# A change to a kernel

A Trainium2 kernel in Tile. Each change is traced through the code before it is run; then its result is given, and at the end why.

## The inputs

From the reference program:

~~~python
D_MODEL = 2048
BATCH = 1
SEQ = 512
DEPTH = 2
D_FOURIER = D_MODEL // 2
FOURIER_GROUPS = 8
FOURIER_GROUP_DIM = D_FOURIER // FOURIER_GROUPS
V_HEAD_DIM = 128
D_ATTN = D_MODEL // 2
N_HEADS = D_ATTN // V_HEAD_DIM
QK_NOPE_DIM = 128
QK_ROPE_DIM = 64
QK_HEAD_DIM = QK_NOPE_DIM + QK_ROPE_DIM
Q_LORA_RANK = D_MODEL // 4
KV_LORA_RANK = D_MODEL // 8
D_MIX = D_FOURIER + D_ATTN
IN_SPLITS = (D_FOURIER, D_FOURIER, Q_LORA_RANK, KV_LORA_RANK, QK_ROPE_DIM, D_ATTN)
D_IN = sum(IN_SPLITS)
ROPE_THETA = 10000.0
Q_BLOCK = 128
NORM_EPS = 1e-6
DEEPNORM_ALPHA = (2 * DEPTH) ** 0.25
DEEPNORM_BETA = (8 * DEPTH) ** -0.25
kernel_name = "hybrid_fnet_mla_deepnorm_adaln"
_drawn_inputs = setup_inputs
def setup_inputs(seed: int = 0) -> dict:
    key = jax.random.key(seed)
    ks = jax.random.split(key, 16)
    f32 = jnp.float32
    x = jax.random.normal(ks[0], (BATCH, SEQ, D_MODEL), f32)
    c = jax.random.normal(ks[1], (BATCH, D_MODEL), f32)
    offs = jax.random.randint(ks[2], (BATCH, 1), 0, SEQ, dtype=jnp.int32)
    positions = (jnp.arange(SEQ, dtype=jnp.int32)[None, :] + offs).astype(jnp.int32)
    w_ada = jax.random.normal(ks[3], (DEPTH, D_MODEL, 3 * D_MODEL), f32) * D_MODEL ** -0.5
    b_ada = 0.02 * jax.random.normal(ks[4], (DEPTH, 3 * D_MODEL), f32)
    w_in = jax.random.normal(ks[5], (DEPTH, D_MODEL, D_IN), f32) * D_MODEL ** -0.5
    q_norm = 1.0 + 0.02 * jax.random.normal(ks[6], (DEPTH, Q_LORA_RANK), f32)
    w_q_b = jax.random.normal(ks[7], (DEPTH, Q_LORA_RANK, N_HEADS * QK_HEAD_DIM), f32) * Q_LORA_RANK ** -0.5
    kv_norm = 1.0 + 0.02 * jax.random.normal(ks[8], (DEPTH, KV_LORA_RANK), f32)
    w_kv_b = jax.random.normal(ks[9], (DEPTH, KV_LORA_RANK, N_HEADS * (QK_NOPE_DIM + V_HEAD_DIM)), f32) * KV_LORA_RANK ** -0.5
    w_fmix = jax.random.normal(ks[10], (DEPTH, FOURIER_GROUPS, FOURIER_GROUP_DIM, FOURIER_GROUP_DIM), f32) * FOURIER_GROUP_DIM ** -0.5
    w_out = jax.random.normal(ks[11], (DEPTH, D_MIX, D_MODEL), f32) * (D_MIX ** -0.5 * DEEPNORM_BETA)
    ln_g = 1.0 + 0.02 * jax.random.normal(ks[12], (DEPTH, D_MODEL), f32)
    ln_b = 0.02 * jax.random.normal(ks[13], (DEPTH, D_MODEL), f32)
    return {"x": x, "c": c, "positions": positions, "w_ada": w_ada, "b_ada": b_ada,
            "w_in": w_in, "q_norm": q_norm, "w_q_b": w_q_b, "kv_norm": kv_norm,
            "w_kv_b": w_kv_b, "w_fmix": w_fmix, "w_out": w_out, "ln_g": ln_g, "ln_b": ln_b}
def setup_inputs(seed=0):
    import zlib
    import numpy as np
    out = dict(_drawn_inputs(seed))
    spreads = {}
    factors = {'b_ada': 7.037, 'q_norm': 8.0, 'w_q_b': 4.681, 'kv_norm': 8.0}
    for name, (base, spread) in spreads.items():
        noise = np.random.default_rng([zlib.crc32(name.encode()), seed]).standard_normal(out[name].shape)
        drawn = base * np.exp(spread * noise) if base else spread * noise
        out[name] = __import__('jax').numpy.asarray(drawn.astype(out[name].dtype))
    for name, factor in factors.items():
        out[name] = (out[name] * factor).astype(out[name].dtype)
    return out
~~~

## The kernel

This version passes the check below. Parts that the changes do not touch are left out, as marked.

~~~python
import math
from contextlib import ExitStack
import concourse.bass as bass
import concourse.tile as tile
from concourse import mybir
from concourse.masks import make_identity
from concourse._compat import with_exitstack
F32 = mybir.dt.float32
F32R = mybir.dt.float32r
I32 = mybir.dt.int32
AF = mybir.ActivationFunctionType
ALU = mybir.AluOpType
AX = mybir.AxisListType
PSUM = bass.MemoryType.PSUM
DRAM = bass.MemoryType.DRAM
P = 128
S = 512
D = 2048
NT = S // P
NK = D // P
H = 8
G = 8
DEPTH = 2
DIN = 3904
U0, Z0, CQ0, CKV0, ZA0 = 0, 1024, 2048, 2560, 2880
# ... lines 26 to 33 left out
class Unit:
    def __init__(self, load, conv):
        self.load_fn, self.conv_fn = load, conv
        self.raw = self.out = None
    def load(self):
        if self.raw is None:
            self.raw = self.load_fn()
    def conv(self):
        if self.out is None:
            self.load()
            self.out = self.conv_fn(self.raw)
class Stream:
# ... lines 46 to 51 stand in the diff
        self.start(1)
        self.pos += 1
        return self.units[self.pos - 1].out
    def start(self, extra=0):
        i, n = self.pos, len(self.units) if self.limit is None else self.limit
        for j in range(i, min(n, i + extra + self.ac)):
            self.units[j].conv()
        for j in range(i, min(n, i + extra + self.ar)):
            self.units[j].load()
@with_exitstack
def trunk_kernel(ctx: ExitStack, tc: tile.TileContext, x, c, positions, w_ada, b_ada, w_in, q_norm,
                 w_q_b, kv_norm, w_kv_b, w_fmix, w_out, ln_g, ln_b, dft, chan, invf, odds, out):
# ... lines 64 to 73 stand in the diff
    wrp = ctx.enter_context(tc.tile_pool(name="wrp", bufs=3))
    acp = ctx.enter_context(tc.tile_pool(name="acp", bufs=2))
    bp = ctx.enter_context(tc.tile_pool(name="bp", bufs=35))
    adp = ctx.enter_context(tc.tile_pool(name="adp", bufs=6))
    t2p = ctx.enter_context(tc.tile_pool(name="t2p", bufs=9))
    smp = ctx.enter_context(tc.tile_pool(name="smp", bufs=4))
    psa = ctx.enter_context(tc.tile_pool(name="psa", bufs=4, space=PSUM))
    psm = ctx.enter_context(tc.tile_pool(name="psm", bufs=4, space=PSUM))
    drp = ctx.enter_context(tc.tile_pool(name="drp", bufs=1, space=DRAM))
    uid = [0]
    def nm(s):
        uid[0] += 1
        return f"{s}{uid[0]}"
    def big(shape, dt=F32R):
        return bp.tile(shape, dt, tag="b", name=nm("b"))
    def wraw(shape):
        return wrp.tile(shape, F32, tag="wr", name=nm("wr"))
    def t2(shape, dt=F32):
        return t2p.tile(shape, dt, tag="t2", name=nm("t2"))
    def sm(n, tag):
        return smp.tile([P, n], F32, tag=tag, name=nm(tag), bufs=4 if tag in ('mx', 'ssum') else 2)
    def pa():
        return psa.tile([P, 512], F32, tag="pa", name=nm("pa"))
    def pm():
        return psm.tile([P, 512], F32, tag="pm", name=nm("pm"))
    def f(ap):
        return ap.bitcast(F32)
    def split(hi, lo, src):
        A.copy(hi, src)
        V.tensor_tensor(lo, src, f(hi), op=ALU.subtract)
    def mm3(o, lh, ll, rh, rl, first, last):
        PE.matmul(o, lh, rh, start=first, stop=False)
        PE.matmul(o, lh, rl, start=False, stop=False)
        PE.matmul(o, ll, rh, start=False, stop=last)
# ... lines 108 to 118 left out
    for tb in range(NT):
# ... lines 120 to 125 left out
    ident = const.tile([P, P], F32, name="ident")
    make_identity(nc, ident)
    odd = const.tile([1, 258], F32R, name="odd")
    GP.dma_start(odd, odds)
    identr = const.tile([P, P], F32R, name="identr")
    V.tensor_copy(identr, ident)
    mhalf = const.tile([P, 4], F32, name="mhalf")
    V.memset(mhalf, -0.5)
    cact = const.tile([P, NK], F32, name="cact")
    A.activation(cact, ct, AF.Silu)
    def rsqrt_eps(dst, src, n, tag, mul=1.0):
        t = sm(n, tag + "_v")
        V.tensor_scalar(t, src, mul, EPS, op0=ALU.mult, op1=ALU.add)
        GP.tensor_tensor(dst, t, mhalf[:, :n], op=ALU.pow)
    pv = pm()
    PE.transpose(out=pv[:, :108], in_=vec, identity=ident[:108, :108])
    vecT = const.tile([P, 108], F32, name="vecT")
    V.tensor_copy(vecT, pv[:, :108])
# ... lines 144 to 150 stand in the diff
        w, o = sum(n for _, n in pieces), 0
        if l == 0 and pieces[0][0] < SZ[0] * P:
            t = big([P, nr, w], F32)
        else:
            t = adp.tile([P, nr, w], F32, tag="ada", name=nm("ada"))
        for c0, n in pieces:
            (GP if l == 1 and c0 >= 32 * P else SP).dma_start(t[:, :, o:o + n],
                         w_ada[l].rearrange("(p r) c -> p r c", p=P)[:, r:r + nr, c0:c0 + n])
            o += n
        return t
    def ada_finish(l, red, c0, n, parts):
        m, b = (t.rearrange("p (a k) -> p a k", k=16)[:, c0 // 16:c0 // 16 + parts, c0 % 16:c0 % 16 + n]
                for t in (modT[l], vecT[:, 48 * l:48 * l + 48]))
# ... lines 164 to 173 left out
    def ada(l, pieces, cols, tiles=None):
# ... lines 175 to 177 left out
        acc = acp.tile([P, 1024], F32, tag="acc", name=nm("acc"))[:, :two * w].rearrange("p (a n) -> p a n", a=two)
# ... lines 179 to 209 left out
    def finish_late(steps=None):
        for e in list(late):
            if steps is not None:
                e[0] -= steps
            if steps is None or e[0] <= 0:
                late.remove(e)
                e[1]()
# ... lines 217 to 225 left out
        for k0, nk in STEPS[1:]:
# ... lines 227 to 229 left out
        for l, lo, hi in ((0, 32, 48), (1, 0, 32), (1, 32, 48)):
# ... lines 231 to 234 left out
    bg = background()
    stop = [False]
    credit = [0.0]
    def bg_step(n):
        finish_late(1)
        credit[0] += n
        while credit[0] >= 0.999:
            credit[0] -= 1.0
            if not stop[0]:
                stop[0] = next(bg, False)
# ... lines 245 to 247 left out
        rstd = sm(1, tag + "_rstd")
# ... lines 249 to 252 left out
    def normalise(t, sums=None):
        nmr, nmean = sm(1, 'nmr'), sm(1, 'nmean')
        if sums is not None:
            acc, rstd = sm(2, 'lnacc'), sm(1, 'ln_rstd')
            def junk():
                return adp.tile([P, 1024], F32, tag="ada", name=nm("junk"))
            V.tensor_scalar(nmean, sums[:, 0:1], sums[:, 1:2], -1.0 / D, op0=ALU.add, op1=ALU.mult)
            for j in range(2):
                A.activation(junk(), t[j], AF.Square, bias=nmean, accum_out=acc[:, j:j + 1])
            var = sm(1, 'var')
            V.tensor_scalar(var, acc[:, 0:1], acc[:, 1:2], None, op0=ALU.add)
            rsqrt_eps(rstd, var, 1, 'ln', 1.0 / D)
        else:
            stats = bns()
            for j in range(4):
                V.bn_stats(stats[:, j], t[j // 2][:, (j % 2) * 512:(j % 2) * 512 + 512])
            mv, rstd = ln_stats(stats, 'ln')
            V.tensor_scalar(nmean, mv[:, 0:1], -1.0, None, op0=ALU.mult)
        V.tensor_tensor(nmr, nmean, rstd, op=ALU.mult)
        for j in range(2):
            A.activation(t[j], t[j], AF.Identity, scale=rstd, bias=nmr)
    def transposed(xh, k):
        ps = pm()
        for tb in range(NT):
# ... lines 277 to 279 left out
    def make_h(l, src, k):
        t = t2([P, S])
        A.activation(t, src, AF.Identity, scale=modT[l][:, 16 + k:17 + k], bias=modT[l][:, k:k + 1])
        hk = big([P, 2, S])
        split(hk[:, 0], hk[:, 1], t)
        return hk
    for tb in range(NT):
        normalise(xt[tb])
    def dense(src, row0, col0, n, nr=2):
        def load():
            t = wraw([P, nr, n])
            SP.dma_start(t, src[row0:row0 + nr * P, col0:col0 + n].rearrange("(r p) c -> p r c", p=P))
            return t
        def conv(t):
            h, l = big([P, nr, n]), big([P, nr, n])
# ... lines 295 to 300 stand in the diff
        return vecT[:, 104 + 2 * l + i:105 + 2 * l + i]
    def scaled(hi, lo, src, g):
        A.activation(hi, src, AF.Copy, scale=g)
        V.scalar_tensor_tensor(out=lo, in0=src, scalar=g, in1=f(hi), op0=ALU.mult, op1=ALU.subtract)
    def wq_unit(l, h0, nh, off, n):
        def load():
            t = wraw([P, 4, nh, n])
            for k in range(4):
                SP.dma_start(t[:, k], w_q_b[l, k * P:(k + 1) * P, :].rearrange(
                    "p (h c) -> p h c", c=192)[:, h0:h0 + nh, off:off + n])
            return t.rearrange("p k h c -> p k (h c)")
        def conv(t):
            s = [big([P, 2, 2, nh * n]) for _ in range(2)]
            for k in range(4):
                scaled(s[k // 2][:, 0, k % 2], s[k // 2][:, 1, k % 2], t[:, k], gcol(l, k))
            return lambda a, k: s[k // 2][:, a, k % 2]
        return Unit(load, conv)
    def wkv_unit(l, h0):
        def load():
            t = wraw([P, 2, 512])
            SP.dma_start(t, w_kv_b[l, :, h0 * 256:h0 * 256 + 512].rearrange("(k p) c -> p k c", p=P))
            return t
        def conv(t):
            s = [big([P, 2, 512]) for _ in range(2)]
            for k in range(2):
                scaled(s[k][:, 0], s[k][:, 1], t[:, k], kcol(l, k))
            return lambda a, k: s[k][:, a].rearrange("p (h s c) -> p h s c", h=2, s=2)
        return Unit(load, conv)
    st = Stream(4, 2)
    ends = []
    CQ, CKV, UA, UB = (CQ0, 512), (CKV0, 320), (U0, 512), (U0 + 512, 512)
    ZF = [(Z0, 512), (Z0 + 512, 512)]
    ZA = [(ZA0, 512), (ZA0 + 512, 512)]
    FIRST = [UA, UB, CQ, CKV] + ZF + ZA
    LAST = [UA, CQ, CKV, UB] + ZF + ZA
    def add_groups(src, groups):
        for c0, n in groups:
            for k2 in range(8):
                st.add(dense(src, k2 * 256, c0, n))
    for l in range(DEPTH):
        if l == 0:
            for k0, nk in STEPS:
                for g in FIRST if k0 + nk < NK else LAST:
                    for i, (k, n) in enumerate(pairs(k0, nk)):
                        if k0 + nk == NK and g == ZA[1] and i in (0, 4 // RN0):
# ... lines 346 to 352 stand in the diff
                st.add(dense(w_in[l], k2 * 256, *ZA[1]))
        for h0 in range(0, H, 2):
            st.add(wkv_unit(l, h0))
            st.add(wq_unit(l, h0, 2, 0, 128))
        add_groups(w_out[l], [(c0, 512) for c0 in range(0, D, 512)])
        ends.append(len(st.units))
    def tm_half(banks, w, act, k0, n, first, last, tbs=range(NT)):
        wh, wl = w
        nr = wh.shape[1]
        for tb in tbs:
            ts = slice(tb * P, (tb + 1) * P)
            for i in range(nr):
                a = act[k0 + i]
                mm3(banks[tb][:, :n], a[:, 0, ts], a[:, 1, ts], wh[:, i], wl[:, i],
                    first and i == 0, last and i == nr - 1)
    def fm_half(banks, w, act, k0, first, last):
        wh, wl = w
        nr = wh.shape[1]
        for j in range(4):
            js = slice(j * P, (j + 1) * P)
            for i in range(nr):
                a = act[k0 + i]
                mm3(banks[j], wh[:, i, js], wl[:, i, js], a[:, 0], a[:, 1],
                    first and i == 0, last and i == nr - 1)
    def fourier_weights(l):
        cw, dt = [[None, None], [None, None]], []
        cc = big([P, 2, P], F32)
        GP.dma_start(cc, chan.rearrange("a p c -> p a c"))
        wf = big([P, G, P], F32)
        SP.dma_start(wf, w_fmix[l].rearrange("g m d -> m g d"))
        for hf in range(2):
            for a in range(2):
                ps = pm()
                PE.matmul(ps, cc[:, a], wf[:, hf * 4:hf * 4 + 4].rearrange("p g d -> p (g d)"),
                          start=True, stop=True)
                t = big([P, 2, 512])
                split(t[:, 0], t[:, 1], ps)
                cw[a][hf] = t
        for k in range(2):
            t = big([P, 2, S])
            for a in range(2):
# ... lines 394 to 399 stand in the diff
        sin_t = const.tile([P, NT, 32], F32, name="sin_t")
        cos_t = const.tile([P, NT, 32], F32, name="cos_t")
        ang = t2([P, NT, 32])
        V.tensor_tensor(ang, posf.unsqueeze(2).broadcast_to([P, NT, 32]),
                        invt.unsqueeze(1).broadcast_to([P, NT, 32]), op=ALU.mult)
        turns = t2([P, NT, 32])
        V.tensor_scalar(turns, ang, 1.0 / TWO_PI, MAGIC, op0=ALU.mult, op1=ALU.add)
        V.tensor_scalar(turns, turns, MAGIC, None, op0=ALU.subtract)
        for part_ in (C1, C2, C3):
            V.scalar_tensor_tensor(out=ang, in0=turns, scalar=-part_, in1=ang, op0=ALU.mult, op1=ALU.add)
        V.tensor_scalar(ang, ang, 3.1415925, -3.1415925, op0=ALU.min, op1=ALU.max)
        A.activation(sin_t, ang, AF.Sin)
        A.activation(cos_t, ang, AF.Sin, scale=0.5)
        V.tensor_tensor(cos_t, cos_t, cos_t, op=ALU.mult)
# ... lines 414 to 419 left out
                t = adp.tile([P, 2, S], F32, tag="ada", name=nm("xT"))
# ... lines 421 to 427 left out
    tiles0 = ada_tiles(0, pieces0)
    st.units[0].conv()
    st.units[1].load()
    make_xT(2, XE)
    for _ in ada(0, pieces0, cols0, tiles0):
        pass
    st.units[1].conv()
    finish_late()
    h = [None] * NK
    for k in range(SZ[0]):
# ... lines 438 to 489 stand in the diff
        yf = []
        def fourier(ug, u):
            for j in range(4):
                js = slice(j * P, (j + 1) * P)
                ps, pt = pm(), pm()
                for k in range(2):
                    mm3(ps[:, 0:258], u[k][:, 0, js], u[k][:, 1, js], dt[k][:, 0, 0:258], dt[k][:, 1, 0:258],
                        k == 0, False)
                for a in range(2):
                    PE.matmul(ps[:, 0:258], u[2][0:1, a, js], odd, start=False, stop=a == 1)
                for k in range(2):
                    mm3(pt[:, 0:256], u[2 + k][:, 0, js], u[2 + k][:, 1, js], dt[k][:, 0, 256:512],
                        dt[k][:, 1, 256:512], k == 0, k == 1)
                at = big([P, 2, S])
# ... lines 504 to 510 left out
                pp, pq = pm(), pm()
                mm3(pp[:, 0:258], cwt[:, 0, js], cwt[:, 1, js], at[:, 0, 0:258], at[:, 1, 0:258], True, True)
                mm3(pq[:, 0:256], swt[:, 0, js], swt[:, 1, js], at[:, 0, 256:512], at[:, 1, 256:512], True, True)
                ev = t2([P, 258])
                A.copy(ev, pp[:, 0:258])
                V.tensor_tensor(y[:, 1:256], ev[:, 1:256], pq[:, 1:256], op=ALU.subtract)
                V.tensor_tensor(y[:, 257:512], ev[:, 1:256], pq[:, 1:256], op=ALU.add)
                V.tensor_copy(y[:, 0:257:256], ev[:, 0:257:256])
                yield
        def folded(src):
            u = [None] * 4
            for k in range(2):
                b, e, o = t2([P, S]), t2([P, S]), t2([P, S])
                A.copy(b, src[k + 2])
                V.tensor_tensor(e, src[k], b, op=ALU.add)
                V.tensor_tensor(o, src[k], b, op=ALU.subtract)
                for i, v in ((k, e), (k + 2, o)):
# ... lines 528 to 535 stand in the diff
        def gate_f(zg, zs):
            for j in range(4):
                y = yf[zg * 2 + j // 2][:, j % 2]
                V.tensor_tensor(y, y, zs[j], op=ALU.mult)
        def silu(banks, dst=None):
            zs = [t2([P, S]) if dst is None else dst[j] for j in range(4)]
            for j in range(4):
                A.activation(zs[j], banks[j], AF.Silu)
            return zs
        def latent(src, n, nt):
            if l == 0:
# ... lines 547 to 563 stand in the diff
            for tb in range(NT):
                PE.transpose(out=ps[:, tb * P:(tb + 1) * P], in_=p[tb][:, k * P:(k + 1) * P], identity=ident)
            t = big([P, 2, S])
            split(t[:, 0], t[:, 1], ps)
            return t
        def rotary_key(p):
            kr = t2([P, NT, 64])
            krt = t2([P, NT, 32])
            for tb in range(NT):
                x1, x2 = p[tb][:, 256:288], p[tb][:, 288:320]
                V.tensor_tensor(kr[:, tb, 0:32], x1, cos_t[:, tb], op=ALU.mult)
                V.tensor_tensor(krt[:, tb], x2, sin_t[:, tb], op=ALU.mult)
                V.tensor_tensor(kr[:, tb, 0:32], kr[:, tb, 0:32], krt[:, tb], op=ALU.subtract)
                V.tensor_tensor(kr[:, tb, 32:64], x2, cos_t[:, tb], op=ALU.mult)
# ... lines 578 to 584 stand in the diff
        def transposed_key(kb):
            t = big([P, 2, S])
            for a in range(2):
                ps = pm()
                for tb in range(NT):
                    PE.transpose(out=ps[:, tb * P:(tb + 1) * P].bitcast(F32R),
                                 in_=kb[:, a, tb].rearrange("p d c -> p (d c)"), identity=identr)
                A.copy(t[:, a], ps)
            return t
        cq, ckv, krs = [], [], []
        def latent_q(src):
            p = latent(src, 512, 512)
            yield
            cq.extend(to_feat(p, k) for k in range(4))
        def latent_kv(src):
            p = latent(src, 256, 320)
            kb = rotary_key(p)
            yield
            ckv.extend(to_feat(p, k) for k in range(2))
            yield
            krs.append(transposed_key(kb))
        y = []
        qrs, vs, qs, ks = {}, {}, {}, {}
        def rotary_queries(n):
            pending = []
            for i, (hh, tb) in enumerate((hh, tb) for hh in range(0, H, 4) for tb in range(NT)):
# ... lines 611 to 619 left out
                ts = slice(tb * P, (tb + 1) * P)
# ... lines 621 to 726 left out
        def spill(zg, zs):
            for j in range(4):
                SP.dma_start(szd[zg * 4 + j], zs[j])
        if l == 0:
            for step, (k0, nk) in enumerate(STEPS):
# ... lines 732 to 764 left out
                if step == 0:
                    keep = [pa() for _ in range(NT)]
# ... lines 767 to 774 left out
                def pieces(gen, then=iter(())):
                    def run():
                        next(then, None)
                        for _ in range(2):
                            next(gen, None)
                    return run
                fa = fourier(0, folded(k_group(UA, keep)))
                pq = k_group(CQ, [pm() for _ in range(NT)])
                pkv = k_group(CKV, pas(), pieces(fa))
                lq = latent_q(pq)
                next(lq)
                ub = k_group(UB, pas(), pieces(fa, lq))
                drain(fa)
                lkv = latent_kv(pkv)
                next(lkv)
                fb = fourier(1, folded(ub))
                for i, g in enumerate(ZF):
                    zs = k_group(g, pas(), pieces(fb, lkv))
                    silu(zs, zs)
                    if i == 0:
                        gate_f(0, zs)
                drain(fb)
                gate_f(1, zs)
                rq = rotary_queries(RN0)
                for i, g in enumerate(ZA):
                    zs = k_group(g, pas(), runner(rq) if i else lambda: None)
                    silu(zs, zs)
                    spill(i, zs)
# ... lines 803 to 829 stand in the diff
            if i < len(todo):
                hd, qh = todo[i]
                if l == 0:
                    bg_step(AP)
                es[i] = scores(hd, qh)
                if qh == 1 and hd % 2 == 0 and hd + 2 < H:
                    project(hd + 2)
            if 0 <= i - PL < len(todo):
                pts[i - PL] = probs_T(es.pop(i - PL))
            if i < 4:
                for k in range(2 * i, 2 * i + 2):
                    t = big([P, 2, S])
# ... lines 842 to 845 left out
        st.limit = ends[l]
        rt = [[None, None] for _ in range(NT)]
# ... lines 848 to 854 left out
        def finish_rows(tb):
            mv, rstd = ln_stats(stats[tb], 'out')
            sums = sm(2, 'sums')
            ts = slice(tb * P, (tb + 1) * P)
            n = 512 if l == 1 and tb == NT - 1 else 1024
            for c0 in range(0, D, n):
                j, cs = c0 // 1024, slice(c0 % 1024, c0 % 1024 + n)
                t = rt[tb][j][:, cs]
                V.scalar_tensor_tensor(out=t, in0=t, scalar=mv[:, 0:1], in1=lgb[0][j][:, cs],
                                       op0=ALU.subtract, op1=ALU.mult)
                V.scalar_tensor_tensor(out=t, in0=t, scalar=rstd, in1=lgb[1][j][:, cs], op0=ALU.mult, op1=ALU.add,
                                       accum_out=sums[:, j:j + 1] if l == 0 else None)
                if l == 0:
                    GP.dma_start(xs[ts, c0:c0 + n], t)
# ... lines 869 to 879 stand in the diff
                    tm_half(banks, st.next(), y, k2 * 2, 512, k2 == 0, k2 == 7)
                    if g == 0:
                        tb, j = k2 // 2, k2 % 2
# ... lines 883 to 890 stand in the diff
                if l == 0:
                    while not stop[0]:
                        bg_step(1)
                    finish_late()
                banks = [pa() for _ in range(NT)]
                for k2 in range(KO):
                    tm_half(banks, st.next(), y, k2 * 2, 512, k2 == 0, False)
                ws = [st.next() for _ in range(KO, 8)]
                for i, src in enumerate((ln_g, ln_b)):
# ... lines 900 to 906 stand in the diff
                        mm3(banks[tb], y[k][:, 0, ts], y[k][:, 1, ts], wh[:, k % 2], wl[:, k % 2],
# ... lines 908 to 921 stand in the diff
def _shape_constants():
    import numpy as np
    n = np.arange(256)[:, None]
    a = 2.0 * np.pi * (n * np.arange(257)[None] % S) / S
    d = np.concatenate([np.cos(a), np.sin(a[:, 1:256])], axis=1)
    d[0, :257] = 1 - np.arange(257) % 2
    d = d.astype(np.float32)
    u = d.view(np.uint32)
    hi = ((u + 0x7FF + ((u >> 12) & 1)) & np.uint32(0xFFFFF000)).view(np.float32)
    m = np.arange(P)
    b = 2.0 * np.pi * (np.outer(m, m) % P) / P
    chan = (np.stack([np.cos(b), np.sin(b)]) / 256.0).astype(np.float32)
# ... lines 934 to 936 left out
def kernel(**inputs):
# ... lines 938 to 950 left out
    for name, a in given.items():
        arrays[f"in_{name}_dram"] = a
        args.append(nc.dram_tensor(f"in_{name}_dram", a.shape, _mybir.dt.from_np(a.dtype), kind="ExternalInput").ap())
    for i, (shape, dtype) in enumerate(_OUTS):
        dt = _mybir.dt.from_np(_np.dtype(dtype))
        args.append(nc.dram_tensor(f"out_{i}_dram", shape, dt, kind="ExternalOutput").ap())
# ... lines 957 to 963 left out
~~~

## The check

Each version is built for the chip and then run in the instruction-level simulator with its race detector on. The run must end, and the outputs must be finite and agree with the reference within bounds. A version can fail by a data race, a semaphore race, a deadlock, NaN or inf, wrong values, a read of memory that it has not written, or a refusal by the build. The simulator fills memory that was never written with NaN and refuses most reads of bytes that still belong to an earlier tile. Tile gives a tile its slot at its first write; tiles of one tag take their slots in the order in which the code first writes them, while other ready work may be reordered; a deadlock over slots is found when the kernel is built. The race detector takes semaphore waits and drains, with what follows from them, as order. Queue order serves between TensorE's matmuls and transposes, except in the row-tile case below; on another engine it does not order a compute instruction's write after an earlier compute instruction's read, whatever the distance. It also counts as data races, when nothing orders them, two engines on one PSUM bank and 32-partition quadrant, reads included; two matmuls from different row tiles of one tiling mode into one bank and quadrant; and two Pool instructions in which different Q7 cores both read or both write the same 16 partitions, the cores being counted from each operand's start partition. A wait on an engine's compute instruction covers its earlier compute instructions. Most reads of SBUF or PSUM bytes last written under another tensor's name are refused, padding included.

## Change 1, to the kernel above

~~~diff
--- before.py
+++ after.py
@@ -46,6 +46,8 @@
     def __init__(self, ahead_raw, ahead):
         self.units, self.ar, self.ac, self.pos = [], ahead_raw, ahead, 0
         self.limit = None
+    def ahead(self, raw, conv):
+        self.ar, self.ac = raw, conv
     def add(self, u):
         self.units.append(u)
     def next(self):
@@ -64,10 +66,12 @@
     nc = tc.nc
     SZ = [1, 2, 3, 4, 6]
     LEADS = [0.5, 0.6, 0.7, 0.5, 0.5]
-    ZP, ZL, AP, CP, G1 = 0.5, 1.0, 1.0, 1.4, 0.7
-    DL0, DLY, LATE1 = 2, 3, 4
+    ZP, ZL, AP, CP, G0, G1 = 0.5, 1.0, 1.0, 1.4, 0.7, 1.2
+    DL0, DLY = 2, 3
     KO = 2
     NE, HA = 5, 2
+    ROWS = [0, 2, 1, 3]
+    FW, UAH = 2, 6
     XE, RN0, PL, WL = 8, 2, 1, 2
     V, A, GP, PE, SP = nc.vector, nc.scalar, nc.gpsimd, nc.tensor, nc.sync
     const = ctx.enter_context(tc.tile_pool(name="const", bufs=1))
@@ -144,7 +148,7 @@
     for l in range(DEPTH):
         V.tensor_scalar(vecT[:, 48 * l + 16:48 * l + 32], vecT[:, 48 * l + 16:48 * l + 32], 1.0, None, op0=ALU.add)
     xs = drp.tile([S, D], F32, name="xs")
-    szd = drp.tile([H, P, S], F32, name="szd")
+    szd = drp.tile([2 * H, P, S], F32, name="szd")
     gated = drp.tile([DEPTH, D], F32, name="gated")
     modT = [const.tile([P, 48], F32, name=f"modT{l}") for l in range(DEPTH)]
     def ada_load(l, r, nr, pieces):
@@ -295,6 +299,32 @@
             split(h, l, t)
             return h, l
         return Unit(load, conv)
+    orow = const.tile([P, NK], F32, name="orow")
+    xacc = [None]
+    def fold_unit(src, k):
+        def load():
+            t = wraw([P, 1024])
+            SP.dma_start(t, src[k * P:(k + 1) * P, U0:U0 + 1024])
+            return t
+        def conv(t):
+            w, hi, lo = big([P, 1024], F32), big([P, 1024]), big([P, 1024])
+            c = t.rearrange("p (g c) -> p g c", c=P)
+            e = w[:, 0:512].rearrange("p (g c) -> p g c", c=64)
+            V.tensor_tensor(e[:, :, 1:64], c[:, :, 1:64], c[:, :, 127:64:-1], op=ALU.add)
+            V.tensor_tensor(w[:, 520:1024].rearrange("p (g c) -> p g c", c=63), c[:, :, 1:64], c[:, :, 127:64:-1],
+                            op=ALU.subtract)
+            A.copy(e[:, :, 0], c[:, :, 0])
+            A.copy(w[:, 512:520], c[:, :, 64])
+            split(hi, lo, w)
+            r = orow[:, k:k + 1]
+            if k == 0:
+                xacc[0] = acp.tile([P, 1024], F32, tag="acc", name=nm("xacc"))
+                V.tensor_scalar(xacc[0][:, :520], w[:, :520], r, None, op0=ALU.mult)
+            else:
+                V.scalar_tensor_tensor(out=xacc[0][:, :520], in0=w[:, :520], scalar=r, in1=xacc[0][:, :520],
+                                       op0=ALU.mult, op1=ALU.add)
+            return hi, lo
+        return Unit(load, conv)
     def gcol(l, i):
         return vecT[:, 96 + 4 * l + i:97 + 4 * l + i]
     def kcol(l, i):
@@ -346,7 +376,10 @@
                             st.add(wq_unit(l, 4 * (i > 0), 4, 128, 64))
                         st.add(dense(w_in[l], k * P, *g, n))
         else:
-            add_groups(w_in[l], [UA, UB] + ZF + [CQ, CKV] + ZA[:1])
+            add_groups(w_in[l], [ZA[0], ZF[0]])
+            for k in range(NK):
+                st.add(fold_unit(w_in[l], k))
+            add_groups(w_in[l], [ZF[1], CQ, CKV])
             for k2 in range(8):
                 if k2 in (0, 4):
                     st.add(wq_unit(l, k2, 4, 128, 64))
@@ -394,6 +427,49 @@
                 GP.dma_start(t[:, a], dft[a, k * P:(k + 1) * P, :])
             dt.append(t)
         return cw, dt
+    def folded_constants(l):
+        def keep(shape, dt=F32R):
+            n[0] += 1
+            if n[0] <= 6:
+                return adp.tile(shape, dt, tag="ada", name=nm("fc"))
+            return big(shape, dt)
+        n = [0]
+        cw, nq, dt = [[None, None], [None, None]], [], []
+        cc = big([P, 2, P], F32)
+        GP.dma_start(cc, chan.rearrange("a p c -> p a c"))
+        wf = big([P, G, P], F32)
+        SP.dma_start(wf, w_fmix[l].rearrange("g m d -> m g d"))
+        for hf in range(2):
+            for a in range(3):
+                lhs = big([P, P], F32)
+                if a < 2:
+                    for d in range(2):
+                        V.tensor_copy(lhs[:, d * 64:d * 64 + 64], cc[:, a, 0:64])
+                else:
+                    V.tensor_copy(lhs, cc[:, 0, 64:65].broadcast_to([P, P]))
+                ps = pm()
+                PE.matmul(ps, lhs, wf[:, hf * 4:hf * 4 + 4].rearrange("p g d -> p (g d)"), start=True, stop=True)
+                t = keep([P, 2, 512])
+                if a < 2:
+                    V.memset(f(t), 0.0)
+                    for d in range(2):
+                        rs = slice(d * 64, d * 64 + 64)
+                        o, i = (x.rearrange("p (g e c) -> p g e c", e=2, c=P)[:, :, d] for x in (t[rs, 0], ps[rs]))
+                        A.copy(o, i)
+                        V.tensor_tensor(t[rs, 1].rearrange("p (g e c) -> p g e c", e=2, c=P)[:, :, d], i, f(o),
+                                        op=ALU.subtract)
+                    cw[a][hf] = t
+                else:
+                    for g in range(4):
+                        cs, m = slice(g * P, g * P + P), ident[:, 120 + hf * 4 + g:121 + hf * 4 + g]
+                        scaled(t[:, 0, cs], t[:, 1, cs], ps[:, cs], m)
+                    nq.append(t)
+        for k in range(2):
+            t = keep([P, 2, S])
+            for a in range(2):
+                GP.dma_start(t[:, a], dft[a, k * P:(k + 1) * P, :])
+            dt.append(t)
+        return cw, nq, dt
     def rotary_tables():
         posf = const.tile([P, NT], F32, name="posf")
         V.tensor_copy(posf, posi)
@@ -438,52 +514,67 @@
         h[k] = make_h(0, xT[k // 2][:, k % 2], k)
     st.start()
     make_xT(XE, NK)
-    def half_h(half, k):
+    def pair_h(p, k):
         ps = pm()
-        t = t2([P, S])
-        ts = slice(half * 256, half * 256 + 256)
+        t, v = t2([P, 2, 2, P]), t2([P, 2, 2, P])
         for i in range(2):
-            for tb in (2 * half, 2 * half + 1):
-                o = i * 256 + (tb % 2) * P
-                PE.transpose(out=ps[:, o:o + P], in_=xh[tb][k // 8][:, ((k + i) % 8) * P:][:, :P], identity=ident)
+            for x in range(2):
+                o = (i * 2 + x) * P
+                PE.transpose(out=ps[:, o:o + P], in_=xh[p + 2 * x][k // 8][:, ((k + i) % 8) * P:][:, :P],
+                             identity=ident)
         for i in range(2):
-            m, o = k + i, slice(i * 256, i * 256 + 256)
-            if half == 0:
+            m = k + i
+            A.activation(t[:, i].rearrange("p x t -> p (x t)"), ps[:, i * 256:i * 256 + 256], AF.Identity,
+                         scale=modT[1][:, 16 + m:17 + m], bias=modT[1][:, m:m + 1])
+        V.tensor_tensor(v[:, :, 0], t[:, :, 0], t[:, :, 1], op=ALU.add)
+        V.tensor_tensor(v[:, :, 1], t[:, :, 0], t[:, :, 1], op=ALU.subtract)
+        if p == 0:
+            A.copy(orow[:, k:k + 2], v[:, :, 1, 0])
+        for i in range(2):
+            m = k + i
+            if p == 0:
                 h[m] = big([P, 2, S])
-            A.activation(t[:, o], ps[:, o], AF.Identity, scale=modT[1][:, 16 + m:17 + m], bias=modT[1][:, m:m + 1])
-            split(h[m][:, 0, ts], h[m][:, 1, ts], t[:, o])
+            hi, lo = (h[m][:, a].rearrange("p (x b t) -> p x b t", x=2, b=2)[:, :, p] for a in range(2))
+            split(hi, lo, v[:, i])
     cw = dt = xh = None
     early = []
     for l in range(DEPTH):
         sums = {}
-        def tm_group(g, work=lambda: None):
+        def tm_group(g, work=lambda: None, ada=0):
             banks = [pa() for _ in range(NT)]
             for k2 in range(8):
                 tm_half(banks, st.next(), h, k2 * 2, g[1], k2 == 0, k2 == 7)
-                bg_step(G1)
+                bg_step(ada)
                 if k2 < 7:
                     work()
             return banks
         def first_group():
-            nonlocal cw, dt
-            banks = [pa() for _ in range(NT)]
+            banks = [pa() for _ in range(4)]
+            def part(w, k0, p, last):
+                wh, wl = w
+                for j in range(4):
+                    js = slice(j * P, (j + 1) * P)
+                    o = banks[j].rearrange("p (x b t) -> p x b t", x=2, b=2)[:, :, p]
+                    for i in range(2):
+                        ah, al = (h[k0 + i][:, a].rearrange("p (x b t) -> p x b t", x=2, b=2)[:, :, p]
+                                  for a in range(2))
+                        mm3(o, wh[:, i, js], wl[:, i, js], ah, al, p == 0 and k0 + i == 0, last and i == 1)
             for k2 in range(NE):
-                tm_half(banks, early[k2], h, k2 * 2, 512, k2 == 0, False, (0, 1))
+                part(early[k2], k2 * 2, 0, False)
             for k2 in range(NE, 8):
-                half_h(0, k2 * 2)
+                pair_h(0, k2 * 2)
             for k2 in range(8):
-                half_h(1, k2 * 2)
+                pair_h(1, k2 * 2)
                 if k2 < NE:
-                    tm_half(banks, early[k2], h, k2 * 2, 512, k2 == 0, False, (2, 3))
-            cw, dt = fourier_weights(1)
+                    part(early[k2], k2 * 2, 1, False)
             for k2 in range(NE, 8):
-                tm_half(banks, st.next(), h, k2 * 2, 512, False, k2 == 7)
+                fm_half(banks, st.next(), h, k2 * 2, False, k2 == 7)
             return banks
-        def fm_group(work=lambda: None):
+        def fm_group(work=lambda: None, ada=0):
             banks = [pa() for _ in range(4)]
             for k2 in range(8):
                 fm_half(banks, st.next(), h, k2 * 2, k2 == 0, k2 == 7)
-                bg_step(G1)
+                bg_step(ada)
                 if k2 < 7:
                     work()
             return banks
@@ -528,8 +619,104 @@
                     u[i] = big([P, 2, 512])
                     split(u[i][:, 0], u[i][:, 1], v)
             return u
-        def runner(gen):
-            return lambda: next(gen, None)
+        def u_pass():
+            e, o, b = [pa(), pa()], [pa(), pa()], [pm(), pm()]
+            for k in range(NK):
+                wh, wl = st.next()
+                for p in range(2):
+                    es, os_ = slice(p * P, p * P + P), slice(256 + p * P, 256 + p * P + P)
+                    for bank, ts, cs in ((e[p], es, slice(256, 520)), (b[p], es, slice(0, 256)),
+                                         (o[p], os_, slice(520, 1024))):
+                        mm3(bank[:, :cs.stop - cs.start], h[k][:, 0, ts], h[k][:, 1, ts], wh[:, cs], wl[:, cs],
+                            k == 0, k == NK - 1)
+            un = big([P, 2, 2, 2, P])
+            V.memset(f(un), 0.0)
+            ue, uo = [], []
+            for p in range(2):
+                t = big([P, 2, 512])
+                split(t[:, 0, 256:512], t[:, 1, 256:512], e[p][:, 0:256])
+                split(un[:, 0, p, 0, 120:128], un[:, 0, p, 1, 120:128], e[p][:, 256:264])
+                ue.append(t)
+            for p in range(2):
+                t = big([P, 2, 8, 64])
+                split(t[:, 0, :, 1:64], t[:, 1, :, 1:64], o[p][:, :504].rearrange("p (g c) -> p g c", c=63))
+                for a in range(2):
+                    V.memset(f(t[:, a, :, 0]), 0.0)
+                uo.append(t.rearrange("p a g c -> p a (g c)"))
+            for p in range(2):
+                split(ue[p][:, 0, 0:256], ue[p][:, 1, 0:256], b[p][:, 0:256])
+            onesr = t2([P, P], F32R)
+            V.memset(f(onesr), 1.0)
+            xa = big([P, 1024])
+            xl = big([P, 1024])
+            split(xa[:, :520], xl[:, :520], xacc[0][:, :520])
+            xr = big([1, 2, 512])
+            for c0, c1 in ((0, 256), (256, 520)):
+                ps = pm()
+                PE.matmul(ps[:, :c1 - c0], onesr, xa[:, c0:c1], start=True, stop=False)
+                PE.matmul(ps[:, :c1 - c0], onesr, xl[:, c0:c1], start=False, stop=True)
+                split(xr[0:1, 0, c0:c0 + 256], xr[0:1, 1, c0:c0 + 256], ps[0:1, 0:256])
+                if c1 == 520:
+                    split(un[0:1, 1, 0, 0, 120:128], un[0:1, 1, 0, 1, 120:128], ps[0:1, 256:264])
+            return ue, uo, un, xr
+        def fourier_folded(u):
+            ue, uo, un, xr = u
+            def cosines(dst, kk, rr):
+                ps = pm()
+                for k in range(2):
+                    mm3(ps[:, 0:258], kk[k][0], kk[k][1], dt[k][:, 0, 0:258], dt[k][:, 1, 0:258], k == 0, False)
+                for a in range(2):
+                    PE.matmul(ps[:, 0:258], rr[a], odd, start=False, stop=a == 1)
+                split(dst[:, 0, 0:257], dst[:, 1, 0:257], ps[:, 0:257])
+            an = big([P, 2, S])
+            cosines(an, [(un[:, 0, k, 0], un[:, 0, k, 1]) for k in range(2)], [un[0:1, 1, 0, a] for a in range(2)])
+            yield
+            for b in range(4):
+                bs = slice(b * P, b * P + P)
+                at = big([P, 2, S])
+                cosines(at, [(ue[k][:, 0, bs], ue[k][:, 1, bs]) for k in range(2)], [xr[0:1, a, bs] for a in range(2)])
+                ps = pm()
+                for k in range(2):
+                    mm3(ps[:, 0:256], uo[k][:, 0, bs], uo[k][:, 1, bs], dt[k][:, 0, 256:512], dt[k][:, 1, 256:512],
+                        k == 0, k == 1)
+                split(at[:, 0, 257:512], at[:, 1, 257:512], ps[:, 1:256])
+                yield
+                yf.append(big([P, 2, S], F32))
+                for i in range(2):
+                    g = 2 * b + i
+                    y = yf[-1][:, i]
+                    gs = slice((g % 4) * P, (g % 4) * P + P)
+                    c, s_, n = cw[0][g // 4], cw[1][g // 4], nq[g // 4]
+                    pp, pq = pm(), pm()
+                    mm3(pp[:, 0:258], c[:, 0, gs], c[:, 1, gs], at[:, 0, 0:258], at[:, 1, 0:258], True, False)
+                    mm3(pp[:, 0:258], n[:, 0, gs], n[:, 1, gs], an[:, 0, 0:258], an[:, 1, 0:258], False, True)
+                    mm3(pq[:, 0:256], s_[:, 0, gs], s_[:, 1, gs], at[:, 0, 256:512], at[:, 1, 256:512], True, True)
+                    ev = t2([P, 258])
+                    A.copy(ev, pp[:, 0:258])
+                    V.tensor_tensor(y[:, 1:256], ev[:, 1:256], pq[:, 1:256], op=ALU.subtract)
+                    V.tensor_tensor(y[:, 257:512], ev[:, 1:256], pq[:, 1:256], op=ALU.add)
+                    V.tensor_copy(y[:, 0:257:256], ev[:, 0:257:256])
+                    yield
+        def gates():
+            for j in range(8):
+                sz = t2([P, S])
+                SP.dma_start(sz, szd[H + j])
+                yj = yf[j // 2][:, j % 2]
+                V.tensor_tensor(yj, yj, sz, op=ALU.mult)
+                yield
+        def unfolded(banks, dst):
+            for j in range(4):
+                t, z = t2([P, S]), t2([P, S])
+                A.copy(t, banks[j])
+                V.tensor_tensor(z[:, 0:256], t[:, 0:256], t[:, 256:512], op=ALU.add)
+                V.tensor_tensor(z[:, 256:512], t[:, 0:256], t[:, 256:512], op=ALU.subtract)
+                A.activation(z, z, AF.Silu, scale=0.5)
+                SP.dma_start(szd[dst + j], z)
+        def runner(gen, n=1):
+            def run():
+                for _ in range(n):
+                    next(gen, None)
+            return run
         def drain(gen):
             for _ in gen:
                 pass
@@ -547,17 +734,21 @@
                 p = src
             else:
                 t = [big([P, 2, nt], F32) for _ in range(2)]
-                p = [t[tb // 2][:, tb % 2] for tb in range(NT)]
-                for tb in range(NT):
-                    A.copy(p[tb], src[tb][:, :nt])
+                p = [t[tb % 2][:, tb // 2] for tb in range(NT)]
+                for tb in range(2):
+                    b = t2([P, S])
+                    A.copy(b[:, :nt], src[tb + 2][:, :nt])
+                    V.tensor_tensor(p[tb], src[tb][:, :nt], b[:, :nt], op=ALU.add)
+                    V.tensor_tensor(p[tb + 2], src[tb][:, :nt], b[:, :nt], op=ALU.subtract)
+            half = 0.5 if l else 1.0
             ssq = sm(4, 'ssq')
             for tb in range(NT):
                 junk = t2([P, 512])
                 A.activation(junk[:, :n], p[tb][:, :n], AF.Square, accum_out=ssq[:, tb:tb + 1])
             rstd = sm(4, 'rrstd')
-            rsqrt_eps(rstd, ssq, 4, 'rms', 1.0 / n)
+            rsqrt_eps(rstd, ssq, 4, 'rms', half * half / n)
             for tb in range(NT):
-                V.tensor_scalar(p[tb][:, :n], p[tb][:, :n], rstd[:, tb:tb + 1], None, op0=ALU.mult)
+                V.tensor_scalar(p[tb][:, :n], p[tb][:, :n], rstd[:, tb:tb + 1], half, op0=ALU.mult, op1=ALU.mult)
             return p
         def to_feat(p, k):
             ps = pm()
@@ -578,7 +769,10 @@
                 V.tensor_tensor(krt[:, tb], x1, sin_t[:, tb], op=ALU.mult)
                 V.tensor_tensor(kr[:, tb, 32:64], kr[:, tb, 32:64], krt[:, tb], op=ALU.add)
             kb = big([P, 2, NT, 2, 64])
-            split(kb[:, 0, :, 0], kb[:, 1, :, 0], kr)
+            if l == 0:
+                split(kb[:, 0, :, 0], kb[:, 1, :, 0], kr)
+            else:
+                scaled(kb[:, 0, :, 0], kb[:, 1, :, 0], kr, 0.5)
             for a in range(2):
                 V.tensor_copy(kb[:, a, :, 1], f(kb[:, a, :, 0]))
             return kb
@@ -803,27 +997,27 @@
                     if i == 0:
                         next(rq)
         else:
-            fa = fourier(0, folded(first_group()))
-            ub = tm_group(UB, runner(fa))
-            drain(fa)
-            fb = fourier(1, folded(ub))
-            gate_f(0, silu(fm_group(runner(fb))))
-            zs = silu(fm_group(runner(fb)))
+            unfolded(first_group(), 0)
+            st.ahead(4, UAH)
+            unfolded(fm_group(ada=G0), H)
+            cw, nq, dt = folded_constants(1)
+            st.ahead(4, 2)
+            fb = fourier_folded(u_pass())
+            unfolded(fm_group(runner(fb, FW)), H + 4)
             drain(fb)
-            gate_f(1, zs)
-            lq = latent_q(tm_group(CQ))
+            lq = latent_q(tm_group(CQ, runner(gates())))
             next(lq)
-            lkv = latent_kv(tm_group(CKV, runner(lq)))
+            lkv = latent_kv(tm_group(CKV, runner(lq), G1))
             next(lkv)
-            spill(0, silu(fm_group(runner(lkv))))
             rq = rotary_queries(1)
+            def last():
+                next(lkv, None)
+                next(rq, None)
             next(rq)
-            spill(1, silu(fm_group(runner(rq))))
+            unfolded(fm_group(last, G1), 4)
+            drain(lkv)
         project(0)
         drain(rq)
-        if l == 1:
-            drain(bg)
-            finish_late()
         todo = [(hd, qh) for hd in range(H) for qh in range(2)]
         es, pts = {}, {}
         for i in range(len(todo) + WL):
@@ -869,11 +1063,12 @@
                 else:
                     SP.dma_start(out[0, ts, c0:c0 + n], t)
             if l == 0:
-                normalise(rt[tb], sums if tb < NT - 1 else None)
+                normalise(rt[tb], sums if tb != ROWS[-1] else None)
         for g in range(4):
             gs = slice(g * 512, (g + 1) * 512)
             gb = t2([P, 512])
-            SP.dma_start(gb, gated[l:l + 1, gs].broadcast_to([P, 512]))
+            if l == 0 or g > 0:
+                SP.dma_start(gb, gated[l:l + 1, gs].broadcast_to([P, 512]))
             if g < 3:
                 banks = [pa() for _ in range(NT)]
                 for k2 in range(8):
@@ -883,8 +1078,12 @@
                         rt[tb][j] = big([P, 1024], F32)
                         SP.dma_start(rt[tb][j], (x[0] if l == 0 else xs)[tb * P:(tb + 1) * P,
                                                                          j * 1024:(j + 1) * 1024])
-                    if l == 0:
+                    if l == 0 or g == 0:
                         bg_step(CP)
+                if l == 1 and g == 0:
+                    drain(bg)
+                    finish_late()
+                    SP.dma_start(gb, gated[l:l + 1, gs].broadcast_to([P, 512]))
                 for tb in range(NT):
                     residual(g, tb, banks[tb], gb)
             else:
@@ -900,7 +1099,7 @@
                     lgb[i] = [adp.tile([P, 1024], F32, tag='ada', name=nm('lgb')) for _ in range(2)]
                     for j in range(2):
                         SP.dma_start(lgb[i][j], src[l:l + 1, j * 1024:(j + 1) * 1024].broadcast_to([P, 1024]))
-                for tb in range(NT):
+                for tb in ROWS if l == 0 else range(NT):
                     ts = slice(tb * P, (tb + 1) * P)
                     for k in range(KO * 2, NK):
                         wh, wl = ws[k // 2 - KO]
@@ -908,14 +1107,14 @@
                             k == 0, k == NK - 1)
                     residual(g, tb, banks[tb], gb)
                     finish_rows(tb)
-                    if l == 0 and tb == HA:
+                    if l == 0 and tb == ROWS[HA]:
                         xh = rt
                         st.limit = None
                         for k2 in range(NE):
-                            half_h(0, k2 * 2)
+                            pair_h(0, k2 * 2)
                             early.append(st.next())
         if l == 0:
-            stop[0], credit[0] = False, -LATE1
+            stop[0], credit[0] = False, 0.0
 _INS = ['x', 'c', 'positions', 'w_ada', 'b_ada', 'w_in', 'q_norm', 'w_q_b', 'kv_norm', 'w_kv_b',
         'w_fmix', 'w_out', 'ln_g', 'ln_b']
 _OUTS = [((1, 512, 2048), 'float32')]
~~~

### Trace

1. The hunks, in order.
 - `Stream.ahead` resets the look-ahead counts.
 - Constants: `G0`, `ROWS`, `FW`, `UAH` are added and `LATE1` goes.
 - `szd` doubles to `[2 * H, P, S]` in DRAM.
 - `orow` [P,16], `xacc` (tag `acc`, 2 slots) and `fold_unit` (tags `wr`, `b`) are new.
 - The unit order for layer 1 becomes ZA[0], ZF[0], 16 fold units, ZF[1], CQ, CKV, then ZA[1].
 - `folded_constants` uses six `ada` slots, some `b` slots and `pm` banks.
 - `pair_h` replaces `half_h`. `first_group` accumulates two column halves of each bank.
 - `u_pass`, `fourier_folded`, `gates` and `unfolded` are new. `latent` and `rotary_key` gain a factor 0.5 in layer 1.
 - The layer 1 sequence, the `gb` load, the background steps and the row order `ROWS` change.

2. Layout of `h` under `pair_h`. For p=0, `xh[p + 2 * x]` names blocks 0 and 2, and `v[:, :, 0]` and `v[:, :, 1]` are their sum and difference. `h[m]` viewed as (x b t) at `[:, :, p]` gives columns 0:128 (sum) and 256:384 (difference) for p=0, then 128:256 and 384:512 for p=1. Both pairs together fill all 512 columns. Does the early call use unfinished rows? It runs at `tb == ROWS[HA]`, which is row 1, after rows 0, 2 and 1. Pair 0 needs rows 0 and 2 only, so this closes.

3. `first_group` and PSUM bits. `start` is true only for `p == 0 and k0 + i == 0`. That matmul clears the bits of the whole 2 KiB bank on its quadrants, as the Trainium skill's PSUM page states for `first_mm`. The p=1 columns then meet clear bits and overwrite on their first matmul. For NE=5, units 0 to 4 cover p=0 and later p=1; units 5 to 7 go through `fm_half` over all 512 columns with `last` at k2=7. Each half receives k = 0..15 once, in program order on one queue. This is sound.

4. `fold_unit` widths. `c[:, :, 127:64:-1]` has indices 127 to 65, 63 of them, matching `1:64`. `w` holds 512 sums (column 0 of each group from `A.copy`), 8 middle channels at 512:520, and 8*63 = 504 differences at 520:1024. All 1024 columns are written before `split(hi, lo, w)`. A step of -1 is within what the VectorE page allows; whether the slicing syntax accepts it does not show in the printed lines. `orow[:, k:k+2]` is written by the p=0 calls for k2 = 0..7, before the folds that read it. `xacc` starts with a full write of `[:520]` at k=0, so it reads nothing stale.

5. `folded_constants`. There are 2*3 = 6 calls of `keep` in the first loop, filling six `ada` slots of 4 KiB; the two `dt` tiles go to `b`. The background `ada` tiles share the tag, and their prefetch lines are left out, so a slot cycle cannot be formed from the printed lines. Vector operands `t[rs, 1]`, PSUM `i`, and `f(o)` all begin at partition 0 or 64 together, with one PSUM input. `memset(f(t), 0.0)` covers the tile before the sparse parts are filled; zero is exact in either dtype. Whether the builder objects to an F32R operand partly written through an F32 view is not decided by these lines.

6. `b` slots at two tight places, 35 in all. On entering `folded_constants`: 16 `h`, 6 fold units ahead at 2 each (12), `cc`, `wf`, `lhs`: 31. Late in `fourier_folded`, inside the ZF[1] group at b=3: 16 `h`, 6 weight tiles, 2 `dt`, 2 `ue`, 2 `uo`, `xr`, `an`, `at`, and three `yf`: 34. `un` is free after `cosines(an, ...)`, and the fourth `yf` follows the last readers of `ue`, `uo` and `xr`. Both places fit by this count.

7. `u_pass` banks and writes. Four `pa` and two `pm` banks are held through 16 trips, with widths 264, 256 and 504, each at most 512. `ue[p]` gets columns 256:512 from `e` and 0:256 from `b`. `uo[p]` gets 1:64 of each group by `split` and column 0 by `memset`. `un` is zeroed whole. `xr` gets 0:256 on the first trip and 256:512 on the second. `xa` and `xl` are written in `:520` only, and the matmuls read 0:256 and 256:520. Every read here is of written bytes.

8. `fourier_folded`, first the `at` tiles. `cosines(at, ...)` ends with `split(dst[:, 0, 0:257], dst[:, 1, 0:257], ps[:, 0:257])`, columns 0 to 256 of both halves. Then `split(at[:, 0, 257:512], at[:, 1, 257:512], ps[:, 1:256])` writes 257 to 511. So `at[:, 0, 0:258]` and `at[:, 0, 256:512]` are wholly written. The bank's own 258 columns come from the matmuls.

9. Does `an` get the same treatment? It is `an = big([P, 2, S])`, and its only writer is `cosines(an, ...)`, which stops at column 256. No line writes `an[:, :, 257]`. The reader, for b=0, i=0 onward, is
 `mm3(pp[:, 0:258], n[:, 0, gs], n[:, 1, gs], an[:, 0, 0:258], an[:, 1, 0:258], False, True)`.
 It streams columns 0 to 257, 258 of them, so column 257 of `an[:, 0]` (bytes 1028 to 1031 of the slot) and of `an[:, 1]` (3076 to 3079) is read on all 128 partitions without a write by this tile.

10. Could a later use make that harmless? `ev` copies 258 columns, but only columns 0, 1:256 and 256 are used, so `pp` column 257 never reaches the output. That excuses the value, not the access. The `b` tag has 35 slots and has cycled many times in layer 0, so the slot holds an earlier tile's bytes under another name; the check refuses such a read, and untouched memory would be NaN. `an` is the same tile object for all 8 groups, so nothing about scheduling changes it.

11. Remaining places. `unfolded` writes `szd[0..3]`, `[8..11]`, `[12..15]` and `[4..7]`; `gates` reads `szd[8..15]` after three of those calls, inside `[2 * H]`. `t` holds the two PSUM halves in SBUF before the vector ops, and `scale=0.5` undoes the fold. `latent` reads one PSUM input per op, and `half * half / n` with the factor `half` restores the scale. Row order `ROWS` ends at 3, where `sums` is None as the old last row was. In layer 1, `gb` for g=0 is first written after `drain(bg)` and `finish_late()`, before `residual`; no read precedes it.

12. Ranking. The only certain fault is the read of column 257 in `an`, met on every schedule at the first group's `pp` accumulation. The possible earlier stops are at build: the negative step, the zero fill of F32R tiles through F32 views, and a slot cycle over `ada` with left-out lines. None is shown by the code. The forecast is a refused read of bytes this tile never wrote.

Verdict before the run: it reads memory that it has not written, or goes out of bounds (chance of passing: 4 in 100).

### Result

The version read memory that it had not written, or went out of bounds.

~~~text
RuntimeError: Attempt to read data for sbuf tensor b1589_8395 (id: 1210) accessed memory that's potentially conflicting with
  - b1558_8209 (line 92, id: 1185)
~~~

## Trying a fix

Step 9 found it. b1589_8395 fits `an`; b1558_8209 is likely a released fold unit's `hi`. The read reaches column 257, so `cosines` must write 258 columns. Separately, `gates()` gets seven calls for eight bodies: j=7 stays ungated and needs a drain.

~~~diff
--- before.py
+++ after.py
@@ -668,5 +668,5 @@
                 for a in range(2):
                     PE.matmul(ps[:, 0:258], rr[a], odd, start=False, stop=a == 1)
-                split(dst[:, 0, 0:257], dst[:, 1, 0:257], ps[:, 0:257])
+                split(dst[:, 0, 0:258], dst[:, 1, 0:258], ps[:, 0:258])
             an = big([P, 2, S])
             cosines(an, [(un[:, 0, k, 0], un[:, 0, k, 1]) for k in range(2)], [un[0:1, 1, 0, a] for a in range(2)])
@@ -1006,5 +1006,7 @@
             unfolded(fm_group(runner(fb, FW)), H + 4)
             drain(fb)
-            lq = latent_q(tm_group(CQ, runner(gates())))
+            gf = gates()
+            lq = latent_q(tm_group(CQ, runner(gf)))
+            drain(gf)
             next(lq)
             lkv = latent_kv(tm_group(CKV, runner(lq), G1))
~~~

The matmuls fill `ps[:, 0:258]`, so the wider split gives `an` every column that is read. In `at`, column 257 is now written twice, and the sine split still comes last, with Tile ordering the overlap. The drain gates the eighth block, a wrong-value fault that the refused read hid. No slot is added in `b`; one more `t2` use follows the group. Left-out lines and later values of the new layer 1 path remain the risk. Chance of passing: 77 in 100.

The patched version passed the check.

The pass confirms both hunks together; neither was tested alone, and the patched version was not run on a chip. The wider split gives column 257 of `an` a real value, and the drain runs the eighth gate: a cure that gives up no part of the change. In `at`, column 257 is written twice, which orders the sine split behind the first write; only `an` needed the extra column. The pass does not confirm which tile held the slot before.

## Why change 1 failed

The rule that decides the refusal comes from the check: most reads of SBUF or PSUM bytes last written under another tensor's name are refused, and this matmul's read of `an` is one of them. Before the change there was no `an`.

The second fault's rule is Python's: a generator does only what its calls ask for. `gate_f` gated in a plain loop over j, so no call count entered.

On a chip only the checker objects to the first fault: each moving column gives its own output column, and the stale one of `pp` is dropped. The missing gate would give wrong values there too (neither was run on a chip).

The trace in hindsight. The forecast was right. Step 9 decided it, and the message bears step 10 out: the slot held an earlier tile's bytes.

Step 11 is false in "`gates` reads `szd[8..15]`": with seven calls, `szd[15]` is not read and the second half of `yf[3]` stays ungated. Step 12 is therefore false in "The only certain fault": wrong values would have followed (the patch mended both, so this fault was not run alone). The trace named no second fault. Step 5's builder doubt and step 12's build-time doubts are settled too: the build went through to the run.

To carry over. When one helper fills several tiles, compare the columns it writes with the columns each reader streams, since one tile may have a second writer that another lacks. When a generator is stepped inside a loop, count its yields against the calls, or drain it before its work is needed.
